# A change to a kernel

A Trainium2 kernel in raw Bass for eight cores. Each change is traced through the code before it is run; then its result is given, and at the end why.

## The reference

~~~python
import jax, jax.numpy as jnp
from jax import lax
import numpy as np
D_MODEL = 1024
BATCH = 4
SEQ = 8192
DEPTH = 1
CHUNK = 64
MIX_WIDTH = D_MODEL
CONV_WIDTH = MIX_WIDTH // 2
CONV_GROUPS = 8
CONV_K = 3
GMLP_WIDTH = MIX_WIDTH - CONV_WIDTH
GMLP_HEADS = 8
GMLP_HEAD_DIM = GMLP_WIDTH // GMLP_HEADS
GMLP_BLOCK = 128
D_FF = 4 * D_MODEL
IN_PROJ = 3 * CONV_WIDTH + 2 * GMLP_WIDTH
EPS = 1e-6
kernel_name = "hybrid_conv_gmlp_parallel_block"
def rmsnorm(x, g):
    xf = x.astype(jnp.float32)
    y = xf * lax.rsqrt(jnp.mean(xf * xf, axis=-1, keepdims=True) + EPS)
    return (y * g.astype(jnp.float32)).astype(x.dtype)
def layernorm(x, g, b):
    xf = x.astype(jnp.float32)
    mu = jnp.mean(xf, axis=-1, keepdims=True)
    xc = xf - mu
    y = xc * lax.rsqrt(jnp.mean(xc * xc, axis=-1, keepdims=True) + EPS)
    return (y * g.astype(jnp.float32) + b.astype(jnp.float32)).astype(x.dtype)
def causal_depthwise_conv(z, w):
    s = z.shape[1]
    zp = jnp.pad(z, ((0, 0), (CONV_K - 1, 0), (0, 0)))
    y = zp[:, 0:s] * w[:, 0]
    for k in range(1, CONV_K):
        y = y + zp[:, k:k + s] * w[:, k]
    return y
def spatial_gating(v, w_s, b_s):
    bsz, s, _ = v.shape
    nb = s // GMLP_BLOCK
    idx = jnp.arange(GMLP_BLOCK)
    mask = (idx[None, :] // CHUNK) <= (idx[:, None] // CHUNK)
    w = jnp.where(mask[None], w_s, jnp.zeros_like(w_s))
    vb = v.reshape(bsz, nb, GMLP_BLOCK, GMLP_HEADS, GMLP_HEAD_DIM)
    out = jnp.einsum('hij,bnjhd->bnihd', w, vb)
    out = out + jnp.transpose(b_s)[None, None, :, :, None]
    return out.reshape(bsz, s, GMLP_WIDTH)
def setup_inputs(seed: int = 0) -> dict:
    key = jax.random.key(seed)
    ks = jax.random.split(key, 16)
    f32 = jnp.float32
    nrm = lambda k, shape, scale: (jax.random.normal(k, shape, f32) * scale)
    return {
        "x": jax.random.normal(ks[0], (BATCH, SEQ, D_MODEL), f32),
        "norm1_g": 1.0 + nrm(ks[1], (DEPTH, D_MODEL), 0.02),
        "w_in": nrm(ks[2], (DEPTH, D_MODEL, IN_PROJ), D_MODEL ** -0.5),
        "conv_w": nrm(ks[3], (DEPTH, CONV_WIDTH, CONV_K), CONV_K ** -0.5),
        "gmlp_ln_g": 1.0 + nrm(ks[4], (DEPTH, GMLP_WIDTH), 0.02),
        "gmlp_ln_b": nrm(ks[5], (DEPTH, GMLP_WIDTH), 0.02),
        "gmlp_ws": nrm(ks[6], (DEPTH, GMLP_HEADS, GMLP_BLOCK, GMLP_BLOCK), GMLP_BLOCK ** -0.5),
        "gmlp_bs": 1.0 + nrm(ks[7], (DEPTH, GMLP_HEADS, GMLP_BLOCK), 0.02),
        "out_norm_conv_g": 1.0 + nrm(ks[8], (DEPTH, CONV_WIDTH), 0.02),
        "out_norm_gmlp_g": 1.0 + nrm(ks[9], (DEPTH, GMLP_WIDTH), 0.02),
        "w_out": nrm(ks[10], (DEPTH, MIX_WIDTH, D_MODEL), MIX_WIDTH ** -0.5),
        "norm2_g": 1.0 + nrm(ks[11], (DEPTH, D_MODEL), 0.02),
        "w_up": nrm(ks[12], (DEPTH, D_MODEL, D_FF), D_MODEL ** -0.5),
        "w_down": nrm(ks[13], (DEPTH, D_FF, D_MODEL), D_FF ** -0.5),
        "final_g": 1.0 + nrm(ks[14], (D_MODEL,), 0.02),
    }
def reference(x, norm1_g, w_in, conv_w, gmlp_ln_g, gmlp_ln_b, gmlp_ws, gmlp_bs,
              out_norm_conv_g, out_norm_gmlp_g, w_out, norm2_g, w_up, w_down, final_g):
    c = CONV_WIDTH
    for l in range(DEPTH):
        h = rmsnorm(x, norm1_g[l])
        p = jnp.einsum('bsd,de->bse', h, w_in[l])
        b_gate = p[..., 0:c]
        c_gate = p[..., c:2 * c]
        xc = p[..., 2 * c:3 * c]
        u = p[..., 3 * c:3 * c + GMLP_WIDTH]
        v = p[..., 3 * c + GMLP_WIDTH:]
        y_a = b_gate * causal_depthwise_conv(c_gate * xc, conv_w[l])
        v = layernorm(v, gmlp_ln_g[l], gmlp_ln_b[l])
        y_b = u * spatial_gating(v, gmlp_ws[l], gmlp_bs[l])
        y = jnp.concatenate([rmsnorm(y_a, out_norm_conv_g[l]),
                             rmsnorm(y_b, out_norm_gmlp_g[l])], axis=-1)
        x = x + jnp.einsum('bse,ed->bsd', y, w_out[l])
        h2 = rmsnorm(x, norm2_g[l])
        a = jax.nn.relu(jnp.einsum('bsd,df->bsf', h2, w_up[l]))
        x = x + jnp.einsum('bsf,fd->bsd', a * a, w_down[l])
    return rmsnorm(x, final_g)
~~~

## The kernel

This version passes the check below. Parts that the changes do not touch are left out, as marked.

~~~python
import contextlib
import random
import numpy as np
import concourse.bass as bass
import concourse.mybir as mybir
from concourse.bass_utils import run_bass_kernel_spmd
F32 = mybir.dt.float32
BF16 = mybir.dt.bfloat16
F16 = mybir.dt.float16
ALU = mybir.AluOpType
AF = mybir.ActivationFunctionType
NCORES = 8
# ... lines 13 to 15 left out
TOK = SEQ * BATCH // NCORES
MT = 512
NMT = TOK // MT
NGRP = NMT // 2
# ... lines 20 to 22 left out
KB = 1024
ENGS = ("pe", "act", "dve", "pool", "sp")
DMA_FIRST, DMA_LAT = 2.3, {"sp": 2.0, "act": 2.0, "pool": 3.5}
class Op:
    __slots__ = ("eng", "fn", "dma_key", "deps", "needs_inc", "sem", "semval", "waits", "idx", "occ", "dur",
# ... lines 28 to 36 left out
    def keys(self):
        return [("ps", id(self))]
# ... lines 39 to 41 left out
    def rearrange(self, *a, **k):
        return Late(self.bank, lambda t: self.fn(t).rearrange(*a, **k))
    def ap(self):
        return self.fn(self.bank.phys)
# ... lines 46 to 48 left out
    def __init__(self, rate=310e3):
        self.rate, self.t, self.work = rate, DMA_FIRST, {"sp": [], "pool": [], "act": []}
# ... lines 51 to 72 left out
class Sched:
# ... lines 74 to 78 left out
    def add(self, eng, fn, reads=(), writes=(), occ=0.1, dur=None, dma_key=None, nbytes=0, key=None, banks=(), margin=0.0,
            packet=1.0, group=None):
        op = Op()
        op.margin, op.packet = margin, packet
        op.eng, op.fn, op.dma_key, op.idx, op.nbytes = eng, fn, dma_key, len(self.ops), nbytes
        op.occ = occ
        op.dur = occ + 0.09 if dur is None else dur
        op.key, op.fixed = op.idx if key is None else key, key is not None
        op.banks = banks
        op.opens = None
        for b in banks:
            if not b.ops:
                op.opens = b
            b.ops.append(op)
            b.left += 1
        op.deps, op.needs_inc, op.sem, op.semval, op.waits = [], False, None, None, []
        deps = {}
        for k in reads:
            for w in self.last_w.get(k, ()):
                deps[id(w)] = w
        for k in writes:
            joins = group is not None and self.groups.get(k, (None, None))[0] == group
            for w in self.groups[k][1] if joins else list(self.last_w.get(k, ())) + self.readers.get(k, []):
                deps[id(w)] = w
        for k in reads:
            self.readers.setdefault(k, []).append(op)
        for k in writes:
            if group is not None and self.groups.get(k, (None, None))[0] == group:
                self.last_w[k].append(op)
                continue
            self.groups[k] = (group, list(self.last_w.get(k, ())) + self.readers.get(k, []))
            self.last_w[k] = [op]
            self.readers[k] = []
        deps.pop(id(op), None)
        op.deps = list(deps.values())
        self.ops.append(op)
        return op
# ... lines 116 to 150 left out
    def replay(self, order, late, lat=0.12):
        t_free = {e: 0.0 for e in ENGS}
        queues, cold, end = Queues(), 3.4, 0.0
        for o in order:
# ... lines 155 to 158 left out
            occ = o.occ
# ... lines 160 to 212 left out
    def place(self, ops, phys, lat=0.12):
# ... lines 214 to 231 left out
        while True:
# ... lines 233 to 261 left out
            occ = op.occ
# ... lines 263 to 286 left out
        keys = []
# ... lines 288 to 307 left out
    def emit(self, eng, e):
        waited = {}
        for op in self.by_eng[eng]:
# ... lines 311 to 321 left out
            if op.dma_key is not None:
# ... lines 323 to 325 left out
class Arena:
    def __init__(self, nc, base):
        self.nc, self.base = nc, base
    def buf(self, name, off, shape, dt):
        esz = 4 if dt == F32 else 2
        n = int(np.prod(shape))
        t = self.nc.alloc_sbuf_tensor_at(name, [128] + list(shape), dt, offset=self.base + off)
        return Buf(t, off, n * esz // shape[0])
# ... lines 334 to 338 left out
    def keys(self, i=0, n=1):
        a = self.off + i * self.stride
        b = self.off + (i + n) * self.stride
        return [("sb", p) for p in range(a // KB, (b + KB - 1) // KB)]
def build_program():
    nc = bass.Bass("TRN2", target_bir_lowering=False)
    S = Sched()
    def din(name, shape):
        return nc.dram_tensor(name, shape, F32, kind="ExternalInput").ap()
    xN = din("xN", [NMT, 4, 128, 1024])
    xT = din("xT", [NMT, 128, 8 * MT])
# ... lines 350 to 352 left out
    bsf_d = din("bsf", [128, 4, 128])
    wst_d = din("wst", [128, 8, 128])
    wv_d = din("wv", [128, 8, 512])
    wcxb_d = din("wcxb", [4, 128, 8 * 3 * 128])
    wu_d = din("wu", [128, 8, 512])
    wo_d = din("wo", [2, 128, 4 * 1024])
    wup_d = din("wup", [16, 128, 2048])
# ... lines 360 to 369 stand in the diff
        ar = Arena(nc, base)
        PS = [es.enter_context(nc.psum_tensor(f"PS{i}", [128, MT], F32)) for i in range(8)]
        PRM = ar.buf("PRM", 0, [NPRM], F32)
        ONESD = ar.buf("ONESD", 256, [128], BF16)
        ONESE = ar.buf("ONESE", 512, [128], BF16)
        ONE1 = ar.buf("ONE1", 768, [64], F16)
        SMALL = ar.buf("SMALL", 1 * KB, [64], F32)
        BIAS = ar.buf("BIAS", 2 * KB, [4, 128], F32)
        WST = ar.buf("WST", 4 * KB, [8, 128], F16)
        EPST = SMALL[:, 0:1]
        LNS, LNR, WMEAN = SMALL[:, 4:8], SMALL[:, 8:12], SMALL[:, 16:24]
        SSX, SS1, SSF = SMALL[:, 36:40], SMALL[:, 40:44], SMALL[:, 48:56]
        o = 6
        WV = ar.buf("WV", o * KB, [8, 512], F16)
        WCXB = [ar.buf(f"WCXB{c}", (o + 8 + 6 * c) * KB, [8, 3, 128], F16) for c in range(4)]
        WU = ar.buf("WU", (o + 32) * KB, [8, 512], F16)
        DUMP = [ar.buf(f"DUMP{i}", (o + 40 + i) * KB, [MT], BF16) for i in range(2)]
        DUMPW = ar.buf("DUMPW", (o + 40) * KB, [2, MT], BF16)
        Z = ar.buf("Z", (o + 42) * KB, [4, 640], F32)
        YA = ar.buf("YA", (o + 52) * KB, [4, MT], F32)
        YB = ar.buf("YB", (o + 60) * KB, [4, MT], F32)
        SQ = [ar.buf(f"SQ{i}", (o + a) * KB, [4, MT], BF16) for i, a in enumerate((78, 68))]
        YN = ar.buf("YN", (o + 68) * KB, [7, 4, MT // 2], F16)
        HT = [ar.buf("HT0", (o + 126) * KB, [8, MT], F16), ar.buf("HT1", (o + 82) * KB, [8, MT], F16)]
# ... lines 394 to 400 stand in the diff
        STC = [ar.buf(f"STC{i}", (o + a) * KB, [4, 3, 128], F32) for i, a in enumerate((134, 142, 182, 166, 174))]
        WO = ar.buf("WO", (o + 166) * KB, [7, 4, MT], F16)
        VH = ar.buf("VH", (o + 194) * KB, [4, MT], F16)
        RU = [ar.buf(f"RU{i}", (o + 8 * i) * KB, [7, 4, 128], F16) for i in range(6)]
        RD = [ar.buf(f"RD{i}", (o + 8 * i) * KB, [8, 512], F16) for i in range(6)]
        A2 = ar.buf("A2", (o + 48) * KB, [8, 7, MT], BF16)
        SN = [ar.buf(f"SN{i}", (o + a) * KB, [3, MT], F32) for i, a in enumerate((104, 142, 182))]
        SN4 = ar.buf("SN4", (o + 110) * KB, [MT], F32)
        DUMPF = ar.buf("DUMPF", (o + 112) * KB, [2, MT], BF16)
        H2 = ar.buf("H2", (o + 114) * KB, [7, 4, MT], F16)
        R = [ar.buf("RA", (o + 150) * KB, [8, MT], F32), ar.buf("RB", (o + 166) * KB, [8, MT], F32)]
        GFR = ar.buf("GFR", (o + 188) * KB, [2, MT], F32)
        assert base + (o + 200) * KB <= nc.sbuf_top
        XH = YB[:, 0, 0:8 * HW].rearrange("p (k j) -> p k j", k=8)
        RSH = YB[:, 1, 0:HW]
        CH = YB[:, 2, 0:4 * HW].rearrange("p (c j) -> p c j", c=4)
        ZH = YB[:, 3, 0:4 * HW].rearrange("p (c j) -> p c j", c=4)
        HQ = [ar.buf("HQ0", (o + 68) * KB, [8, HW], BF16), ar.buf("HQ1", (o + 69) * KB, [8, HW], F16)]
        SQH, HH = HQ[0][:, :, :], HQ[1][:, :, :]
        WSB = [ar.buf(f"WSB{i}", (o + 150 + 2 * i) * KB, [MT], F32) for i in range(3)]
# ... lines 421 to 427 left out
        def nxt(name, n):
            v = rot.get(name, 0)
            rot[name] = (v + 1) % n
            return v
# ... lines 432 to 434 left out
        def pe(bank, mms, reads):
            def fn(e):
                ins = None
                for (o_, l, r, st, sp) in mms:
                    ins = e.matmul(real(o_), lhsT=l, rhs=r, start=st, stop=sp, skip_group_check=True)
                return ins
            occ = sum(max(r.shape[-1], 64) for (_o, _l, r, _s, _p) in mms) / 2370.0
            S.add("pe", fn, reads=reads, writes=bank.keys(), occ=occ, dur=occ + 0.2, banks=[bank])
        def act(out, in_, func, reads, writes, n=MT, **kw):
            aps = sum(1 for v in kw.values() if not isinstance(v, (int, float)))
            S.add("act", lambda e: e.activation(out=out, in_=real(in_), func=func, **kw), reads=reads, writes=writes,
                  occ=(n / 1.2 + 100 + 70 * aps) / 1000, dur=(n / 1.2 + 290 + 70 * aps) / 1000,
                  banks=[in_.bank] if isinstance(in_, Late) else [])
        def dve(fn, reads, writes, n=MT, rate=1, src=None):
            S.add("dve", fn, reads=reads, writes=writes, occ=(n / rate + 90) / 960,
                  dur=(n / rate + 237) / 960, banks=[src.bank] if isinstance(src, Late) else [])
        def tt(out, in0, in1, op, reads, writes, n=MT, rate=1):
            dve(lambda e: e.tensor_tensor(out=out, in0=real(in0), in1=in1, op=op), reads, writes, n, rate, in0)
        def stt(out, in0, scalar, in1, op0, op1, reads, writes, n=MT):
            dve(lambda e: e.scalar_tensor_tensor(out=out, in0=real(in0), scalar=scalar, in1=in1, op0=op0, op1=op1),
                reads, writes, n + 53, 1, in0)
        def scale(ap, col, keys, n):
            dve(lambda e: e.tensor_scalar(out=ap, in0=ap, scalar1=col, scalar2=None, op0=ALU.mult), keys + CONST,
                keys, n, 4)
        def dma(eng, out, in_, reads, writes, dkey, nbytes, key=None, margin=0.5, packet=1.0):
            S.add(eng, lambda e: e.dma_start(out=out, in_=in_), reads=reads, writes=writes, dma_key=dkey,
                  nbytes=nbytes, occ={"sp": 0.6, "act": 0.5, "pool": 1.0}[eng], key=key, margin=margin, packet=packet)
        def rstd(out_ap, bank, n, writes, in_ap=None, reads=None):
            act(out_ap, bank[:, 0:n] if in_ap is None else in_ap, AF.Ln,
                (bank.keys() if reads is None else reads) + ONES, writes, n=n, bias=EPST, scale=1.0)
            act(out_ap, out_ap, AF.Exp, writes, writes, n=n, scale=-0.5)
        def halve(q, n):
            h = n // 2
            tt(q[:, 0:h, :], q[:, 0:h, :], q[:, h:n, :], ALU.add, q.keys(0, n), q.keys(0, h), n=h * MT, rate=2)
        def warm(reads, n):
            bank = bank8()
            pe(bank, [(bank[:, 0:128], ONESD[:, :], ONESD[:, :], True, True)] * n, ONES + reads)
        def stats(src, q, n, ones, rows=2, first=False):
            bank = bank8()
            for j in range(0, n, 2):
                act(q[:, j:j + 2, :], src[:, j:j + 2, :], AF.Square, src.keys(j, 2), q.keys(j, 2), n=2 * MT)
            while n > rows:
                halve(q, n)
                n //= 2
            for i in range(0, n, 2):
                pe(bank, [(bank[:, :], ones[:, :], q[:, j, :], j == 0, j == n - 1) for j in (i, i + 1)],
                   q.keys(i, 2) + ONES)
                if first:
                    warm(q.keys(i, 2), 8 if i + 2 < n else 52)
            return bank
        def first(n=[-1000]):
            n[0] += 1
            return n[0]
        def load_x(m, chain=None):
            b = X[(m + 1) % 3]
            for j in range(4):
                after = [] if chain is None else chain[-3]
                landed = [("landed", "x", m, j)]
                dma("sp" if m < 3 else "pool", rows(b, j), xN[m, j], after, b.keys(2 * j, 2) + landed,
                    ("xl", m < 3, (m + 1) % 3, j),
                    4 * 128 * 2 * MT, key=first() if m < 3 else None, margin=0.5 if m < 2 else 4.0)
                if chain is not None:
                    chain.append(landed)
        def load_first(js):
            for j in js:
                src = xT[0, :, 2 * MT * j:2 * MT * (j + 1)].rearrange("p (k t) -> p k t", k=2)
                dma("sp", X[1][:, 2 * j:2 * j + 2, :], src, [], X[1].keys(2 * j, 2), ("xf", j), 4 * 128 * 2 * MT,
                    key=first())
        def rows(b, s):
            return b[:, 2 * s:2 * s + 2, :].rearrange("p a n -> p (a n)")
        def turn(out, in_, reads, writes, dkey, nbytes, group=None, margin=1.0):
            S.add("sp", lambda e: e.dma_start_transpose(out=out, in_=in_), reads=reads, writes=writes, dma_key=dkey,
                  nbytes=2.6 * nbytes, occ=0.6, margin=margin, packet=0.7, group=group)
        def squares(b, s, dump, acc, key):
            act(dump[:, :, :], b[:, 2 * s:2 * s + 2, :], AF.Square, b.keys(2 * s, 2), dump.keys(0, 2) + [key],
                n=2 * MT + 170, accum_out=acc)
# ... lines 511 to 520 stand in the diff
            for s in range(4):
                squares(b, s, DUMPW, SSX[:, s:s + 1], ("ssx", s))
            keys = [("ssx", s) for s in range(4)]
            rstd_rows(SSX, 4, keys, keys)
        def load_h(m, chain=None):
            h = HT[m % 2]
            for k in range(0, 8, 4):
                landed = [("landed", "h", m, k)]
                dma("pool", h[:, k:k + 4, :], xT[m, :, MT * k:MT * (k + 4)].rearrange("p (k t) -> p k t", k=4),
                    chain[-3] if chain else [], h.keys(k, 4) + landed, ("hl", m % 2, k), 4 * 128 * 4 * MT,
                    key=first() if m == 1 else None, margin=1.0 if m == 1 else 3.0, packet=1.7)
# ... lines 532 to 546 stand in the diff
               out.keys(k0, n), n=n * MT)
        def first_norm(m, bank):
            rs, src = (RS1[0], X[1]) if m == 0 else (RSX, HT[1])
            rstd(rs[:, :], bank, MT, rs.keys())
            for k in range(0, 8, 2):
                normalize(HT[m], src, rs, k, 2)
        def halo():
            act(SQH, XH, AF.Square, YB.keys(0), HQ[0].keys(), n=256)
            bank = bank8()
            pe(bank, [(bank[:, 0:HW], ONESD[:, :], SQH[:, k, :], k == 0, k == 7) for k in range(8)],
               HQ[0].keys() + ONES)
            rstd(RSH, bank, HW, YB.keys(1))
            tt(HH, XH, RSH.unsqueeze(1).broadcast_to([128, 8, HW]), ALU.mult, YB.keys(0, 2), HQ[1].keys(), n=8 * HW)
        def halo_c(c):
            w, bank = WCXB[c], bank8()
            pe(bank, [(bank[:, HW * j:HW * (j + 1)], w[:, k, j, :], HH[:, k, :], k == 0, k == 7)
                      for j in range(2) for k in range(8)], HQ[1].keys() + w.keys(0, 8))
            act(CH[:, c, :], bank[:, 0:HW], AF.Identity, bank.keys(), YB.keys(2), n=HW)
            tt(ZH[:, c, :], bank[:, HW:2 * HW], CH[:, c, :], ALU.mult, bank.keys() + YB.keys(2), YB.keys(3), n=HW)
            dve(lambda e: e.tensor_copy(out=Z[:, c, 126:128], in_=ZH[:, c, HW - 2:HW]), YB.keys(3), Z.keys(c), n=2)
        def stage_v(m):
            h = HT[m % 2]
# ... lines 569 to 578 left out
            act(LNR, LNS, AF.Ln, [("lns", t) for t in range(4)] + CONST, [("lnr",)], n=4, bias=EPST, scale=1.0 / 512.0)
            act(LNR, LNR, AF.Exp, [("lnr",)], [("lnr",)], n=4, scale=-0.5)
            for t in range(4):
                act(VH[:, t, :], banks[t][:, :], AF.Identity, banks[t].keys() + [("lnr",)], VH.keys(t),
                    scale=LNR[:, t:t + 1])
        def stage_conv(m, c):
            h, w = HT[m % 2], WCXB[c]
            bC, bX, bB = bank8(), bank8(), bank8()
            nk = 2 if m < 1 else 4
            for k0 in range(0, 8, nk):
                for j, bank in enumerate((bC, bX, bB)):
                    pe(bank, [(bank[:, :], w[:, k, j, :], h[:, k, :], k == 0, k == 7)
                              for k in range(k0, k0 + nk)], h.keys(k0, nk) + w.keys(k0, nk))
            act(Z[:, c, 128:640], bC[:, :], AF.Identity, bC.keys(), Z.keys(c))
            tt(Z[:, c, 128:640], bX[:, :], Z[:, c, 128:640], ALU.mult, bX.keys() + Z.keys(c), Z.keys(c))
            act(YA[:, c, :], Z[:, c, 128:640], AF.Identity, Z.keys(c) + CONST, YA.keys(c), scale=pcol(CW, 3 * c + 2))
            for i in (1, 0):
                stt(YA[:, c, :], Z[:, c, 126 + i:638 + i], pcol(CW, 3 * c + i), YA[:, c, :], ALU.mult, ALU.add,
                    Z.keys(c) + YA.keys(c) + CONST, YA.keys(c))
            tt(YA[:, c, :], bB[:, :], YA[:, c, :], ALU.mult, bB.keys() + YA.keys(c), YA.keys(c))
            act(Z[:, c, 126:128], Z[:, c, 638:640], AF.Identity, Z.keys(c), Z.keys(c), n=2)
        def stage_su(m, c):
            h = HT[m % 2]
# ... lines 602 to 607 left out
            bias_b = BIAS[:, c, :].unsqueeze(1).broadcast_to([128, 4, 128])
            stt(YB[:, c, :].rearrange("p (t i) -> p t i", t=4), bS[:, :].rearrange("p (t i) -> p t i", t=4),
                pcol(GLN, c), bias_b, ALU.mult, ALU.add, bS.keys() + [("BIAS",)] + CONST, YB.keys(c))
            tt(YB[:, c, :], bU[:, :], YB[:, c, :], ALU.mult, bU.keys() + YB.keys(c), YB.keys(c))
        def y_norm(src, q, quads, rows):
            rs = RS1[SQ.index(q)]
            rstd(rs[:, :], stats(src, q, 4, ONESE, rows), MT, rs.keys())
            for i, quad in enumerate(quads):
                ts = slice(i * MT // 2, (i + 1) * MT // 2)
                tt(YN[:, quad, :, :], src[:, :, ts], rs[:, ts].unsqueeze(1).broadcast_to([128, 4, MT // 2]), ALU.mult,
                   src.keys(0, 4) + rs.keys(), YN.keys(quad), n=2 * MT)
        def out_proj(m):
            x = X[(m + 1) % 3]
            for u in range(2):
                def prod(bank, p, first, last):
                    a, b = p
                    pe(bank, [(bank[:, :], YN[:, b, k, 128 * u:128 * u + 128], WO[:, a, k, :], first and k == 0,
                               last and k == 3) for k in range(4)],
                       YN.keys(b) + WO.keys(a))
                def add(h, d_, bank):
                    j = 2 * (2 * h + u) + d_
                    tt(x[:, j, :], bank[:, :], x[:, j, :], ALU.add, bank.keys() + x.keys(j), x.keys(j))
                winograd(prod, add, 0, 1)
                for h in range(2):
                    s = 2 * h + u
                    squares(x, s, DUMPW if m + 1 < NMT else DUMPF, SS1[:, 2 * u + h:2 * u + h + 1], ("ss1", u, h))
                    dma("sp", x1_d[m, s], rows(x, s), x.keys(2 * s, 2), [("x1", m, s)], ("xs", (m + 1) % 3, s),
# ... lines 635 to 637 left out
                for h in range(2):
                    s = 2 * h + u
                    i, ap, hk = normed_rows(x, s, SS1[:, 2 * u + h:2 * u + h + 1], [("ss1", u, h)])
                    dma("act", h2_d[m, 128 * s:128 * s + 128, :], ap, hk, [("h2d", m, s)], ("hs", i), 2 * 128 * 1024)
        def wsum(p, n):
            tt(p[:, 4, :, :], p[:, 3, :, :], p[:, 2, :, :], ALU.add, p.keys(2, 2), p.keys(4), n=4 * n, rate=2)
            tt(p[:, 3:6:2, :, :], p[:, 0:1, :, :].broadcast_to([128, 2, 4, n]), p[:, 3:5, :, :], ALU.subtract,
               p.keys(0) + p.keys(3, 2), p.keys(3) + p.keys(5), n=8 * n, rate=2)
            tt(p[:, 6, :, :], p[:, 1, :, :], p[:, 5, :, :], ALU.add, p.keys(1) + p.keys(5), p.keys(6), n=4 * n, rate=2)
        def combine(p, dst, src, dkeys, reads, margin):
            i, lkey, skey = dkeys
            dma("pool", p[:, 0:4, :, :], src, reads,
                p.keys(0, 4), lkey, 4 * 128 * 2048, margin=margin, packet=1.7)
# ... lines 651 to 663 stand in the diff
        free = list(range(RG))
        cur = {}
        def load_w(n):
            s, kind = free.pop(0), plan[n]
            if kind[0] == "u":
                b = RU[s]
                dma("sp", b[:, :, :, :], wsu_d[kind[1]].rearrange("p (a k n) -> p a k n", a=7, k=4), [("ws", kind[1])],
# ... lines 671 to 696 stand in the diff
                form(5, 0, 4, ALU.subtract)
                form(3, 0, 3, ALU.subtract)
            else:
                form(6, 1, 5, ALU.add)
            return None
        def tsum(v, kf, n, done=[]):
            tt(v(0, 3, 2), v(1, 3, 1), v(2, 4, 1), ALU.subtract, kf(1) + kf(2) + kf(3), kf(0) + kf(2), n=2 * n, rate=2)
            tt(v(5, 6, 1), v(2, 3, 1), v(1, 2, 1), ALU.subtract, kf(1) + kf(2), kf(5), n=n, rate=2)
            tt(v(6, 7, 1), v(4, 5, 1), v(5, 6, 1), ALU.add, kf(4) + kf(5), kf(6) + done, n=n, rate=2)
        def h2_part(g, h):
            m = 2 * g + h
            for kk in range(2):
                q = ((3, 2), (4, 1))[kk][h]
                turn(H2[:, q, :, :], h2_d[m, :, 512 * kk:512 * kk + 512], [("h2d", m, s) for s in range(4)], h2k(q),
                     ("h2t", q), 2 * 512 * 512, margin=4.0)
                for k in range(4):
                    scale(H2[:, q, k, :], pcol(G2, 4 * kk + k), h2k(q, k), MT)
# ... lines 714 to 719 left out
        def h2k(q, k=None):
            a = H2.off + q * 4 * KB
            return [("sb", p) for p in (range(a // KB, a // KB + 4) if k is None else [a // KB + k])]
        def a2k(q, j):
            return [("sb", (A2.off + (q * 7 + j) * KB) // KB)]
        def load_r(g, s, pace=[]):
            for h in range(2):
                m = 2 * g + h
                dma("pool", rows(R[h], s), x1_d[m, s], [("x1", m, s)] + pace, R[h].keys(2 * s, 2), ("rl", h, s),
                    4 * 128 * 2 * MT, margin=4.0)
        def banks_acd():
            return bank8(), bank8(), bank8()
        def up_unit(q, s):
            bA, bC, bD = banks_acd()
            w = RU[s]
            def prod(bank, p, first, last):
                a, b = p
                pe(bank, [(bank[:, :], w[:, a, k, :], H2[:, b, k, :], first and k == 0, last and k == 3)
                          for k in range(4)], h2k(b) + w.keys(a))
            A, C, Dk = bA.keys(), bC.keys(), bD.keys()
            sn = SN[nxt("sn", 3)]
            def add(i, bank):
                tt(sn[:, i, :], bank[:, :], sn[:, i, :], ALU.add, bank.keys() + sn.keys(i), sn.keys(i))
            def snap(i, bank):
                act(sn[:, i, :], bank[:, :], AF.Identity, bank.keys(), sn.keys(i))
# ... lines 745 to 747 left out
            add(2, bD)
# ... lines 749 to 754 left out
            add(1, bC)
            act(A2[:, q, 3, :], sn[:, 2, :], AF.Square, sn.keys(2), a2k(q, 3))
            prod(bA, P7, False, False)
            add(0, bA)
# ... lines 759 to 761 left out
            stt(A2[:, q, 1:3, :], sn[:, 0:2, :], 0.0, sn[:, 0:2, :], ALU.max, ALU.mult, sn.keys(0, 2),
                a2k(q, 1) + a2k(q, 2), n=2 * MT)
            tsum(lambda i, j, d: A2[:, q, i:j:d, :], lambda j: a2k(q, j), MT, [("up", q)])
        def winograd(prod, add, d1, d2):
            bA, bC, bD = banks_acd()
            prod(bA, P1, True, False)
            add(0, d1, bA)
            prod(bD, P2, True, True)
            add(0, d1, bD)
            prod(bC, P5, True, False)
            add(1, d2, bC)
            prod(bA, P6, False, False)
            add(1, d1, bA)
            prod(bC, P3, False, True)
            add(1, d1, bC)
            prod(bA, P7, False, False)
# ... lines 778 to 784 stand in the diff
            def step(p, w, s):
                a, b = p
                bank = chains[s][p]
                pe(bank, [(bank[:, :], A2[:, q, b, 128 * s:128 * s + 128], w[:, q, :], p in (P1, P2, P5) and q == 0,
                           p in (P2, P3, P4) and q == 7) for q in range(8)],
                   [x for q in range(8) for x in a2k(q, b)] + w.keys(0, 8))
                h, d_ = adds[p]
                b, j = R[h], 2 * s + d_
# ... lines 793 to 805 stand in the diff
                    finish(s)
        def gains(g, s):
            for h in (1, 0):
                squares(R[h], s, DUMPF, SSF[:, 2 * s + h:2 * s + h + 1], ("ssf", s, h))
                rstd_rows(SSF[:, 2 * s + h:2 * s + h + 1], 1, [("ssf", s, h)], [("ssf", s, h)])
        def piece(g, s, after):
            for h in (1, 0):
                b = R[h]
                for d_ in range(2):
                    j = 2 * s + d_
                    stt(b[:, j, :], b[:, j, :], SSF[:, 2 * s + h:2 * s + h + 1], GFR[:, d_, :], ALU.mult, ALU.mult,
                        b.keys(j) + GFR.keys(d_) + [("ssf", s, h)] + after, b.keys(j))
                dma("sp", oN[2 * g + h, s], rows(b, s), b.keys(2 * s, 2), [("out", 2 * g + h, s)], ("os", h, s),
                    4 * 128 * 2 * MT)
        load_first(range(2))
        dma("sp", XH, xh, [], YB.keys(0), ("misc", 4), 128 * KB, key=first())
        dma("sp", PRM[:, :], prm_d, [], [("prm",)], ("misc", 0), 4 * 128 * NPRM, key=first())
        load_first(range(2, 4))
        x0 = X[1]
        gate = [x0.keys(2), x0.keys(4), x0.keys(6)]
        stage = [3, 4, 2, 0, 1]
        def wload(dst, src, name, nbytes):
            landed = [("landed",) + name]
            i = stage.pop(0)
            stage.append(i)
            dma("sp", dst[i], src, gate[-3], STG[i].keys(0, 4) + landed, ("w", i), nbytes, key=first())
            gate.append(landed)
            return i
        def consts(e):
            e.memset(ONESD[:, :], 1.0 / D)
# ... lines 836 to 838 left out
        S.add("dve", consts, writes=[("const0",)], occ=0.6)
# ... lines 840 to 842 left out
        first_norm(0, stats(X[1], XQ[0], 8, ONESD, 8, True))
        def gain(out, in_, col, reads, writes, n):
            dve(lambda e: e.tensor_scalar(out=out, in0=in_, scalar1=col, scalar2=None, op0=ALU.mult),
                reads + CONST, writes, n, 2)
# ... lines 847 to 853 left out
        def load_v(j):
            ks = range(4 * j, 4 * j + 4)
            i = wload([b[:, :, :] for b in STG], wv_d[:, 4 * j:4 * j + 4, :], ("v", j), 1024 * KB)
            for k in ks:
                act(DUMP[k % 2][:, :], STG[i][:, k % 4, :], AF.Identity, STG[i].keys(k % 4),
                    DUMP[k % 2].keys() + [("wm", k)],
                    n=MT + 170, accum_out=WMEAN[:, k:k + 1])
            dve(lambda e: e.tensor_scalar(out=WMEAN[:, 4 * j:4 * j + 4], in0=WMEAN[:, 4 * j:4 * j + 4],
                                          scalar1=-1.0 / 512.0, scalar2=None, op0=ALU.mult),
                [("wm", k) for k in ks], [("wm", k) for k in ks], n=4)
            for k in ks:
                dve(lambda e, k=k: e.tensor_scalar(out=WV[:, k, :], in0=STG[i][:, k % 4, :], scalar1=WMEAN[:, k:k + 1],
                                                   scalar2=pcol(G1, k), op0=ALU.add, op1=ALU.mult),
                    STG[i].keys(k % 4) + [("wm", k)] + CONST, WV.keys(k), n=MT, rate=2)
# ... lines 868 to 873 left out
        after = gate[-3]
        for i, (dst, src) in enumerate(((WSF[0], wst_d[:, 0:4, :]), (WSF[1], wst_d[:, 4:8, :]), (BSF, bsf_d))):
            dma("sp", dst, src, after, WSB[i].keys(), ("misc", i + 1), 256 * KB, key=first())
# ... lines 877 to 880 left out
        load_h(1, gate)
        first_norm(1, stats(HT[1], XQ[1], 8, ONESD, 8))
# ... lines 883 to 887 left out
        def bias():
# ... lines 889 to 895 left out
            tt(BIAS[:, :, :], bank[:, :].rearrange("p (c i) -> p c i", c=4),
               PRM[:, BLN:BLN + 4].unsqueeze(2).broadcast_to([128, 4, 128]), ALU.mult, bank.keys() + CONST, [("BIAS",)])
            tt(BIAS[:, :, :], BIAS[:, :, :], BSF, ALU.add, [("BIAS",)] + WSB[2].keys(), [("BIAS",)])
        def late_loads():
            stage[:] = [0, 1, 2]
            for i, kk, mm in ((0, 0, 0), (1, 1, 0), (2, 1, 1), (3, 0, 1)):
                n = wload([b[:, :, :] for b in STG],
                          wo_d[kk].rearrange("p (k n) -> p k n", k=4)[:, :, MT * mm:MT * (mm + 1)], ("o", i), 1024 * KB)
                for k in range(4):
                    if i < 2:
                        gain(WO[:, i, k, :], STG[n][:, k, :], pcol(GCONV, 4 * kk + k), STG[n].keys(k), [WO.keys(i)[k]], MT)
                    else:
                        act(WO[:, i, k, :], STG[n][:, k, :], AF.Identity, STG[n].keys(k) + CONST, [WO.keys(i)[k]],
                            scale=pcol(GCONV, 4 * kk + k))
            wsum(WO, MT)
            load_x(0, gate)
            load_x(2, gate)
# ... lines 913 to 921 stand in the diff
        def refill(n):
            for _ in range(n):
                if pos["n"] < len(plan):
                    s = load_w(pos["n"])
                    if s is not None:
                        slots.append(s)
                    pos["n"] += 1
        def up(q):
            (s,) = use(1)
# ... lines 931 to 942 stand in the diff
                if m == 0:
                    if c == 1:
                        continue
# ... lines 946 to 952 stand in the diff
            y_norm(YA, SQ[0], (3, 2), 2 if m else 4)
            if last:
# ... lines 955 to 962 stand in the diff
            if m == 0:
                late_loads()
            if m + 2 < NMT:
                x_stats(m + 2)
            y_norm(YB, SQ[1], (4, 1), 2 if m else 4)
            tsum(lambda i, j, d: YN[:, i:j:d, :, :], lambda j: YN.keys(j), 2 * MT)
            if last:
                refill(2)
                up(0)
                up(1)
            else:
                stage_v(m + 1)
# ... lines 975 to 983 stand in the diff
                stage_conv(m + 1, 0)
            if m + 3 < NMT:
                load_x(m + 3)
        dma("pool", GFR[:, :, :].rearrange("p a n -> p (a n)"), gfr_d, [], GFR.keys(0, 2), ("gf",), 4 * 128 * 1024)
        done = None
        for g in range(NGRP):
            for p in range(2):
                for q in range(2 if g == 0 and p == 0 else 0, 8):
                    up(q)
                    if p == 0 and q % 2:
                        if done is not None:
                            piece(g - 1, q // 2, [("up", (1, 3, 5, 7)[q // 2])])
                        if g > 0:
                            load_r(g, q // 2)
                        else:
                            for s_ in ((0, 1), (2,), (3,))[q // 2 - 1]:
                                load_r(g, s_, [("up", q - 2)])
                if p == 1 and g + 1 < NGRP:
                    h2_stage(g + 1)
# ... lines 1003 to 1009 stand in the diff
                    gains(g, s)
        S.schedule(PS)
        dma_keys = S.resolve()
        eng_sems = {e_: es.enter_context(nc.semaphore(f"sem_{e_}")) for e_ in ENGS}
        dma_sems = {k: es.enter_context(nc.semaphore("dma_" + "_".join(str(x) for x in k))) for k in dma_keys}
        S.assign(eng_sems, dma_sems)
        block = es.enter_context(nc.Block())
        @block.tensor
        def _(e):
            S.emit("pe", e)
        @block.scalar
        def _(e):
            S.emit("act", e)
        @block.vector
        def _(e):
            S.emit("dve", e)
        @block.gpsimd
        def _(e):
            S.emit("pool", e)
        @block.sync
        def _(e):
            S.emit("sp", e)
            for k in dma_sems:
                if k[0] == "os":
                    e.wait_ge(dma_sems[k], S.final_dma[k])
    return nc
_CACHE = {}
def _host_inputs(inp):
# ... lines 1038 to 1076 left out
    for c in range(NCORES):
        b, half = c // 2, c % 2
# ... lines 1079 to 1089 left out
def kernel(**inputs):
# ... lines 1091 to 1096 left out
    for c in range(NCORES):
        b, half = c // 2, c % 2
        out[b, half * TOK:(half + 1) * TOK, :] = np.asarray(res.results[c]["oN"]).reshape(TOK, D)
    return out
~~~

## The check

Each version is built for the chip and then run in the instruction-level simulator with its race detector on. The run must end, and the outputs must be finite and agree with the reference within bounds. A version can fail by a data race, a semaphore race, a deadlock, NaN or inf, wrong values, a read of memory that it has not written, or a refusal by the build. The simulator fills memory that was never written with NaN and refuses most reads of bytes that still belong to an earlier tile.

## Change 1, to the kernel above

~~~diff
--- before.py
+++ after.py
@@ -360,10 +360,9 @@
     wdn_d = din("wdn", [2, 4, 128, 4096])
     oN = nc.dram_tensor("oN", [NMT, 4, 128, 1024], F32, kind="ExternalOutput").ap()
     x1_d = nc.dram_tensor("x1_s", [NMT, 4, 128, 1024], F32, kind="Internal").ap()
-    rs_d = nc.dram_tensor("rs_s", [NMT, 1, MT], F32, kind="Internal").ap()
     h2_d = nc.dram_tensor("h2_s", [NMT, MT, 1024], F16, kind="Internal").ap()
     wsu_d = nc.dram_tensor("wsu_s", [16, 128, 3584], F16, kind="Internal").ap()
-    wsd_d = nc.dram_tensor("wsd_s", [2, 7, 128, 8, 512], F16, kind="Internal").ap()
+    wsd_d = nc.dram_tensor("wsd_s", [2, 4, 128, 8, 512], F16, kind="Internal").ap()
     es = contextlib.ExitStack()
     with es:
         base = (nc.sbuf_base + 1023) // 1024 * 1024
@@ -394,7 +393,7 @@
         XQ = [ar.buf(f"XQ{i}", (o + a) * KB, [8, MT], BF16) for i, a in enumerate((126, 90))]
         PREP = [ar.buf(f"PREP{i}", (o + a) * KB, [7, 4, 128], F16) for i, a in enumerate((90, 97))]
         RS1 = [ar.buf(f"RS1{i}", (o + a) * KB, [MT], F32) for i, a in enumerate((78, 68))]
-        HTK = [ar.buf(f"HTK{i}", (o + a) * KB, [2, MT], F16) for i, a in enumerate((106, 108, 198))]
+        HTK = [ar.buf(f"HTK{i}", (o + a) * KB, [2, MT], F16) for i, a in enumerate((104, 106, 108, 198))]
         RSX = ar.buf("RSX", (o + 104) * KB, [MT], F32)
         X = [ar.buf(f"X{i}", (o + a) * KB, [8, MT], F32) for i, a in enumerate((134, 110, 150))]
         STG = [ar.buf(f"STG{i}", (o + a) * KB, [4, MT], F32) for i, a in enumerate((134, 142, 182, 166, 174))]
@@ -511,10 +510,15 @@
         def rstd_rows(ap, n, reads, writes):
             act(ap, ap, AF.Ln, reads + ONES, writes, n=n, bias=EPST, scale=1.0 / D)
             act(ap, ap, AF.Exp, writes, writes, n=n, scale=-0.5)
-        def normed_rows(b, s, col, reads):
-            i = nxt("hth", 3)
-            act(HTK[i][:, :, :], b[:, 2 * s:2 * s + 2, :], AF.Identity, b.keys(2 * s, 2) + reads,
-                HTK[i].keys(0, 2), n=2 * MT, scale=col)
+        def normed_rows(b, s, col, reads, x=False):
+            i = nxt("htx", 2) if x else 2 + nxt("hth", 2)
+            if x:
+                dve(lambda e: e.tensor_scalar(out=HTK[i][:, :, :], in0=b[:, 2 * s:2 * s + 2, :], scalar1=col,
+                                              scalar2=None, op0=ALU.mult),
+                    b.keys(2 * s, 2) + reads, HTK[i].keys(0, 2), n=2 * MT, rate=2)
+            else:
+                act(HTK[i][:, :, :], b[:, 2 * s:2 * s + 2, :], AF.Identity, b.keys(2 * s, 2) + reads,
+                    HTK[i].keys(0, 2), n=2 * MT, scale=col)
             return i, HTK[i][:, :, :].rearrange("p a n -> p (a n)"), HTK[i].keys(0, 2)
         def x_stats(m):
             b = X[(m + 1) % 3]
@@ -532,15 +536,10 @@
                 if chain is not None:
                     chain.append(landed)
         def x_norm(m):
-            h = HT[m % 2]
-            S.add("sp", lambda e: e.dma_start(out=rs_d[m, 0, :].rearrange("(s p) -> p s", s=4), in_=SSX,
-                                              allow_slow_non_contiguous=True),
-                  reads=[("ssx", s) for s in range(4)], writes=[("rsd", m)], dma_key=("rss",), nbytes=64 * KB, occ=0.6,
-                  margin=1.0)
-            dma("sp", RSX[:, :], rs_d[m].broadcast_to([128, MT]), [("rsd", m)], RSX.keys(), ("rsl",), 256 * KB,
-                margin=1.0)
-            for k in range(0, 8, 2):
-                normalize(h, h, RSX, k, 2)
+            b, h = X[(m + 1) % 3], HT[m % 2]
+            for s in range(4):
+                i, ap, keys = normed_rows(b, s, SSX[:, s:s + 1], [("ssx", s)], True)
+                turn(h[:, :, 128 * s:128 * s + 128], ap, keys, h.keys(0, 8), ("xt", i), 2 * 128 * 1024, group=("ht", m))
         def normalize(out, src, rs, k0, n):
             tt(out[:, k0:k0 + n, :], src[:, k0:k0 + n, :],
                rs[:, :].unsqueeze(1).broadcast_to([128, n, MT]), ALU.mult, src.keys(k0, n) + rs.keys(),
@@ -651,13 +650,13 @@
             wsum(p, 128)
             dma("sp", dst, p[:, :, :, :], p.keys(0, 7), [("ws", i)], skey, 2 * 128 * 3584, packet=1.4)
         def prep(i, n):
-            if i < 16:
-                dst = wsu_d[i].rearrange("p (a k n) -> p a k n", a=7, k=4)
-                src = wup_d[i].rearrange("p (a k n) -> p a k n", a=4, k=4)
-            else:
-                dst = wsd_d[0, :, :, i - 16, :].rearrange("a p (k n) -> p a k n", k=4)
-                src = wdn_d[0, :, :, 512 * (i - 16):512 * (i - 15)].rearrange("a p (k n) -> p a k n", k=4)
-            combine(PREP[n], dst, src, (i, ("pl", n), ("ps", n)), WO.keys(3) if i < 2 else [], 5.0)
+            combine(PREP[n], wsu_d[i].rearrange("p (a k n) -> p a k n", a=7, k=4),
+                    wup_d[i].rearrange("p (a k n) -> p a k n", a=4, k=4), (i, ("pl", n), ("ps", n)),
+                    WO.keys(3) if i < 2 else [], 5.0)
+        def half(i, pace):
+            p, a, h = i // 8, (0, 1, 3, 2)[i // 2 % 4], i % 2
+            dma("pool", wsd_d[p, a, 64 * h:64 * h + 64].rearrange("p q n -> p (q n)"), wdn_d[p, a, 64 * h:64 * h + 64],
+                pace, [("wd", p, a, h)], ("wh", i % 4), 4 * 64 * 4096, margin=5.0, packet=1.7)
         P1, P2, P3, P4, P5, P6, P7 = (0, 3), (1, 4), (6, 1), (2, 6), (4, 2), (5, 5), (3, 0)
         RG = len(RU)
         ORDER = (P1, P2, P5, P6, P3, P7, P4)
@@ -671,26 +670,15 @@
                     b.keys(0, 7), ("wl", s), 2 * 128 * 3584, margin=3.0, packet=1.4)
                 return s
             b, (_, p, a) = RD[s], kind
-            if kind[0] == "d":
-                dma("sp", b[:, :, :], wsd_d[p, a], [("wd", 1, a)] if p else [("ws", 16 + q) for q in range(8)], b.keys(0, 8), ("wl", s), 2 * 128 * 4096, margin=3.0,
-                    packet=1.4)
-                return s
             cur[a] = s
             def form(i, x, y, op):
                 d, x, y = RD[cur[i]], RD[cur[x]], RD[cur[y]]
                 for q in (0, 4):
                     tt(d[:, q:q + 4, :], x[:, q:q + 4, :], y[:, q:q + 4, :], op, x.keys(q, 4) + y.keys(q, 4),
                        d.keys(q, 4), n=4 * MT, rate=2)
-                keep(i)
-            def keep(i):
-                d = RD[cur[i]]
-                dma("sp", wsd_d[p, i], d[:, :, :], d.keys(0, 8), [("wd", p, i)], ("wk", cur[i]), 2 * 128 * 4096,
-                    packet=1.4)
-            if kind[0] == "r":
-                dma("pool", b[:, :, :], wdn_d[p, a].rearrange("p (q n) -> p q n", q=8), [], b.keys(0, 8), ("wr", s),
-                    4 * 128 * 4096, margin=5.0, packet=1.7)
-                if a != 3:
-                    keep(a)
+            if kind[0] == "d":
+                dma("sp", b[:, :, :], wsd_d[p, a], [("wd", p, a, h) for h in range(2)], b.keys(0, 8), ("wl", s),
+                    2 * 128 * 4096, margin=3.0, packet=1.4)
             elif a == 4:
                 form(4, 3, 2, ALU.add)
             elif a == 5:
@@ -778,7 +766,7 @@
             add(1, d2, bA)
             prod(bA, P4, False, True)
             add(0, d2, bA)
-        def down(raw, finish):
+        def down(finish):
             chains = [{P1: bA, P6: bA, P7: bA, P4: bA, P2: bD, P5: bC, P3: bC}
                       for bA, bC, bD in (banks_acd() for _ in range(4))]
             adds = {P1: (0, 0), P2: (0, 0), P5: (1, 1), P6: (1, 0), P3: (1, 0), P7: (1, 1), P4: (0, 1)}
@@ -793,13 +781,13 @@
                 tt(b[:, j, :], bank[:, :], b[:, j, :], ALU.add, bank.keys() + b.keys(j), b.keys(j))
             together = 7 if finish is None else 3
             for p in ORDER[:together]:
-                n = cur[p[0]] if raw else use(1)[0]
+                n = cur[p[0]]
                 for s in range(4):
                     step(p, RD[n], s)
                 free.append(n)
                 refill(1)
             if finish is not None:
-                ws = [RD[i] for i in use(4)]
+                ws = [RD[cur[p[0]]] for p in ORDER[3:]]
                 for s in range(4):
                     for p, w in zip(ORDER[3:], ws):
                         step(p, w, s)
@@ -913,9 +901,8 @@
             load_x(1, gate)
         slots = []
         plan = [i for g in range(NGRP) for p in range(2) for i in
-                [("u", 8 * p + q) for q in range(8)] +
-                ([("d", p, q[0]) for q in ORDER] if (g, p) != (0, 1) else
-                 [("r", p, a) for a in (0, 1, 3, 2)] + [("s", p, a) for a in (4, 5, 6)])]
+                [("u", 8 * p + q) for q in range(8)] + [("d", p, a) for a in (0, 1, 3, 2)] +
+                [("s", p, a) for a in (4, 5, 6)]]
         pos = {"n": 0}
         def use(n):
             return [slots.pop(0) for _ in range(n)]
@@ -931,12 +918,17 @@
             up_unit(q, s)
             free.append(s)
             refill(1)
+        def half_some(m):
+            for i in range(2):
+                if m >= 1 and pos["half"] < 16:
+                    half(pos["half"], [("landed", "x", min(m + 2, NMT - 1), 3)])
+                    pos["half"] += 1
         def prep_some(m):
-            if m >= 1 and pos["prep"] < 24:
+            if m >= 2 and pos["prep"] < 16:
                 n = pos["prep"]
                 prep(n, n % 2)
                 pos["prep"] += 1
-        pos["prep"] = 0
+        pos["prep"] = pos["half"] = 0
         for m in range(NMT):
             last = m + 1 == NMT
             for c in range(1, 4):
@@ -946,7 +938,7 @@
                     halo_c(c)
                     if c == 2:
                         bias()
-                if m != 1 or c >= 2:
+                if m != 1 or c >= 1:
                     stage_conv(m, c)
                 if c == 1:
                     prep_some(m)
@@ -955,8 +947,10 @@
                 refill(4)
             for c in range(4):
                 stage_su(m, c)
-                if c in (0, 2) or c == 1 and m < 4:
+                if c in (0, 2):
                     prep_some(m)
+                if c == 3:
+                    half_some(m)
             if last:
                 h2_part(0, 1)
                 h2_sums()
@@ -975,9 +969,8 @@
             if m == NMT - 2:
                 h2_part(0, 0)
             if m + 2 < NMT:
-                load_h(m + 2)
                 x_norm(m + 2)
-            for c in range(2 if m == 0 else 0):
+            for c in range(1 if m == 0 else 0):
                 stage_conv(m + 1, c)
             out_proj(m)
             if not last and m > 0:
@@ -1003,7 +996,7 @@
                 def finish(s):
                     gains(NGRP - 1, s)
                     piece(NGRP - 1, s, [])
-                down(g == 0 and p == 1, finish if g == NGRP - 1 and p == 1 else None)
+                down(finish if g == NGRP - 1 and p == 1 else None)
             done = g
             if g < NGRP - 1:
                 for s in range(4):
~~~

### Trace

1. The diff, hunk by hunk.
 - DRAM: `rs_d` goes, and `wsd_d` shrinks from `[2, 7, ...]` to `[2, 4, ...]`.
 - `HTK` becomes four buffers at o+104, 106, 108 and 198.
 - `normed_rows` gains a DVE branch on `HTK[0..1]`; the ACT branch uses `HTK[2..3]`.
 - `x_norm` becomes four scaled row blocks plus SP transposes into `HT`, keys `("xt", i)`, group `("ht", m)`.
 - `prep` covers 16 up blocks only. New `half` copies `wdn_d` to `wsd_d` on pool, key `("wh", i%4)`.
 - `load_w` drops the "r" kind and `keep`; "d" loads `wsd_d[p, a]`, and "s" forms in SBUF.
 - `down` always takes weights through `cur`.
 - The plan is u, d(0,1,3,2), s(4,5,6) in every pass.
 - `half_some`, the `prep_some` bounds, the conv split at m 0/1 and the removal of `load_h(m + 2)` complete it.

2. Does the new `HTK[0]` overlap live data? It spans 104..106 KiB, exactly `RSX`. `PREP[1]` is 97..104 and `HTK[1]` is 106..108. `RSX` is still read in `first_norm(1, ...)`. `RSX.keys()` yields page 104, and `HTK[0].keys(0, 2)` yields pages 104 and 105, so the first HTK write depends on the readers of page 104. `SN[0]` (104..110) arrives later under the same pages. No unordered overlap is left.

3. The DVE scale: `e.tensor_scalar(out=HTK[i]..., in0=b[:, 2*s:2*s+2, :], scalar1=col, ...)`. F32 SBUF goes to F16 SBUF with a [128,1] F32 scalar, all legal on VectorE. `i`, `b`, `s` and `col` are locals of one call, so the lambda binds correctly. `("ssx", s)` is read, so the next `x_stats` cannot overwrite the column first. `b` is `X[(m+1)%3]`. For m+2=2 it was loaded by `load_x(2, gate)` in `late_loads`, ahead of `x_stats(2)`; for m+2=5 by `load_x(5)` in trip 2. This closes.

4. The transposes: the output is `h[:, :, 128*s:128*s+128]`, [128, 8, 128] F16 from [128, 1024] F16. The element [p, k, t] is token t, channel 128k+p, the layout that `first_norm` left. Starts fall at multiples of 256 bytes, the dtype has two bytes and the destination is SBUF, within the limits of the Trainium skill's DMA page. All printed transposes are issued from SP, so the page's warning about two transposing streams is not met. The four group members write disjoint columns, and each keeps the base deps on the old readers of `HT[m % 2]`. `stage_conv(m, c)` and `stage_su(m, c)` are added before `x_norm(m + 2)`. `HTK[i]` is rewritten only after the DMA that read it, which also orders the `("xt", i)` counts. Closed.

5. Conv coverage. Trip m=0 now adds `stage_conv(1, 0)` only; trip m=1 runs c=1, 2, 3. From m=1, `stage_conv(m + 1, 0)` follows `out_proj(m)`. Each (m, c) occurs once, and the Z tails stay in m order. Nothing is lost.

6. Up weights. `prep_some` acts from m=2, three times a trip (c==1 of the first loop, c in (0, 2) of the second). After trips 2..6 the count is 15; trip 7 adds the sixteenth at c==1, before `refill(4)`. Every `("ws", i)` has a writer before its load.

7. Down weights, group order. Load order is a=0, 1, 3, 2, then 4=3+2, 5 and 6. Slots hold six weights and seven are wanted, with one freed per `ORDER` step. The first step uses P1 (weight 0); form 5 also needs weight 0, and the printed deferred branches end with `form(5, 0, 4)`, `form(3, 0, 3)` in place and `form(6, 1, 5)`. The same "s" machinery stood for (0, 1) before. The lines between are left out; the printed ones show no break.

8. Does every `wsd_d[p, a]` have both halves written? The needed copies are 2·4·2 = 16, i=0..15. The only call is `if c == 3: half_some(m)` in `for c in range(4)`, once a trip. It does `for i in range(2)` under `if m >= 1 and pos["half"] < 16`. `TOK` = 8192·4/8 = 4096 and `NMT` = 4096/512 = 8. The old bounds agree: 3 trips of 4 plus 4 trips of 3 gave exactly 24 preps.
 - m=0: none.
 - m=1: i=0, 1 (p=0, a=0).
 - m=4: i=6, 7 (p=0, a=2).
 - m=7: i=12, 13 (p=1, a=(0,1,3,2)[2]=3).
 The count ends at 14. i=14 and 15, p=1, a=2, h=0 and 1, are never added. `half_some` and `half` are new names, so no unchanged line can call them.

9. Who else could write `wsd_d[1, 2]`? The old `keep` and the `wsd_d` branch of `prep` are removed, and the tensor is `kind="Internal"`. Yet the plan holds `("d", 1, 2)` for every g, and `load_w` issues `dma_start(b[:, :, :], wsd_d[1, 2])` with reads `("wd", 1, 2, h)`. `self.last_w.get(k, ())` returns an empty tuple, so building does not object and no wait is made. The load reads never-written bytes, NaN in the simulator. `form(4, 3, 2, ALU.add)` would spread them to weight 4, then to 5 and the later sums, and `down` would multiply them into R. Every group passes through p=1, so all outputs would be hit.

10. Semaphore `("wh", i % 4)`: halves 0, 4, 8 and 12 share one. Each waits only for an x landing; no buffer ties half 4 to half 0. The Trainium skill's DMA page warns that two DMAs in flight on one semaphore can meet each other's wait. The load of `("d", 0, 0)` would wait on half 0's count. Whether `resolve` or `assign` orders DMAs of one key is in left-out lines, so this stays possible, not shown. If it is not ordered, it would be met before step 9.

11. Weighing: the missing copies 14 and 15 are certain on every schedule; the shared semaphore is only possible. The unwritten block enters by a plain DMA, and its visible effect is NaN in the formed weights, the PSUM sums and the outputs. The forecast is failure by NaN, with an unwritten-read report or a semaphore race as the alternatives.

Verdict before the run: it produces NaN or inf (chance of passing: 3 in 100).

### Result

The version produced NaN or inf.

~~~text
NonfiniteError: wsd_s has 524288 nan elements, 100%
~~~

## Trying a fix

Steps 8 and 9 found this fault. The 524288 elements are one 128·8·512 block of `wsd_s`, matching `wsd_d[1, 2]`, whose halves 14 and 15 are never issued. The repair must add both before that load; three halves in each of the last two trips keep the pacing.

~~~diff
--- before.py
+++ after.py
@@ -920,5 +920,5 @@
             refill(1)
         def half_some(m):
-            for i in range(2):
+            for i in range(2 if m < NMT - 2 else 3):
                 if m >= 1 and pos["half"] < 16:
                     half(pos["half"], [("landed", "x", min(m + 2, NMT - 1), 3)])
~~~

Trips 1 to 5 issue ten halves and trips 6 and 7 three each: sixteen, all added before any load of `wsd_d`. Both keys of block (1, 2) then have a writer to wait for. Halves 14 and 15 reuse `("wh", 2)` and `("wh", 3)`, so the sharing of step 10 remains the risk; the failing run likely passed earlier waits of that kind without a report. A value fault hidden by the NaN is the smaller risk. Chance of passing: 82 in 100.

The patched version passed the check.

The run confirms that sixteen halves are enough and that the patched version passes; it was not run on a chip. This is a cure: every block now has a writer before its load. It gives up the even two halves a trip, and the eight halves of trips 5 to 7 wait for the same landing, x of tile 7. Lowering `m >= 1` to zero would also give sixteen, with trip 0 unpaced. The remark on earlier waits guesses at left-out lines.

## Why change 1 failed

The rule comes from the check and the code: the simulator fills never-written memory with NaN, and a read key without a writer brings no dependency, by `self.last_w.get(k, ())`. Before the change, `keep` and the `wsd_d` branch of `prep` wrote the blocks that the "d" loads read, under keys with a writer. By the code, a chip would be harmed too: it would multiply by whatever that DRAM held (not run).

The trace in hindsight. The forecast before the first run was right. Step 8 decided it with the count of halves, and step 9 found no other writer. Step 11 is false in "its visible effect is NaN in the formed weights, the PSUM sums and the outputs": the message names `wsd_s`, the DRAM source, and shows nothing further on. Step 5's "Each (m, c) occurs once" rests on left-out lines for m = 0, c = 0 and 1. Step 7 is false in "The lines between are left out": old lines 671 to 696 stand in the diff, and its `elif a == 5:` runs straight on into the printed `form(5, 0, 4, ALU.subtract)`, so all of `load_w` can be read. Step 10's doubt about `("wh", i % 4)` was not borne out in the check: the patched version keeps that key and passed the race detector. What orders its DMAs stays open, because `resolve` and `assign` are left out, and the pass says nothing about a chip.

To carry over. When a change spreads a fixed number of copies over loop trips with a guard such as `pos["half"] < 16`, count the calls that pass the other guards. The upper bound does not ensure that the count is reached, and a read key without a writer makes no wait here.
